# A change to a kernel

A Trainium2 kernel in Tile for eight cores. Each change is traced through the code before it is run; then its result is given, and at the end why.

## The inputs

From the reference program:

~~~python
D_MODEL = 1024
BATCH = 1
SEQ = 512
DEPTH = 1
D_MIX = D_MODEL
D_SSM = D_MIX // 2
D_FNO = D_MIX - D_SSM
SSM_GROUP = 16
N_SSM_GROUPS = D_SSM // SSM_GROUP
SSM_STATE = 64
N_FOURIER_GROUPS = 4
FOURIER_GROUP = D_FNO // N_FOURIER_GROUPS
DT_MIN = 1e-3
DT_MAX = 1e-1
PEER_HEADS = 8
PEER_NKEYS = 128
PEER_EXPERTS = PEER_NKEYS * PEER_NKEYS
PEER_TOPK = 16
PEER_QDIM = 256
PEER_HALF = PEER_QDIM // 2
PEER_BLOCK = 128
RMS_EPS = 1e-6
kernel_name = "hybrid_s5_fnet_peer_encoder_block"
~~~

The reference program's inputs, by name, type and shape, before any split over the cores:

~~~text
x: bfloat16 [1, 512, 1024]
norm1_g: bfloat16 [1, 1024]
w_in: bfloat16 [1, 1024, 1024]
ssm_a_re: bfloat16 [1, 2, 32, 64]
ssm_a_im: bfloat16 [1, 2, 32, 64]
ssm_log_step: bfloat16 [1, 2, 32]
ssm_b_re: bfloat16 [1, 2, 32, 64, 16]
ssm_b_im: bfloat16 [1, 2, 32, 64, 16]
ssm_c_re: bfloat16 [1, 2, 32, 16, 64]
ssm_c_im: bfloat16 [1, 2, 32, 16, 64]
ssm_d: bfloat16 [1, 32, 16]
w_glu: bfloat16 [1, 512, 512]
w_fourier: bfloat16 [1, 4, 128, 128]
w_out: bfloat16 [1, 1024, 1024]
norm2_g: bfloat16 [1, 1024]
w_query: bfloat16 [1, 1024, 2048]
sub_keys: bfloat16 [1, 8, 2, 128, 128]
expert_u: bfloat16 [1, 16384, 1024]
expert_v: bfloat16 [1, 16384, 1024]
final_g: bfloat16 [1024]
~~~

## The kernel

This version passes the check below. Parts that the changes do not touch are left out, as marked.

~~~python
import math
import ml_dtypes
import numpy as np
import concourse.bass as bass
from concourse import mybir
A = mybir.AluOpType
AF = mybir.ActivationFunctionType
BF = mybir.dt.bfloat16
F32 = mybir.dt.float32
U32 = mybir.dt.uint32
ET = mybir.EngineType
U16 = mybir.dt.uint16
PSUM = bass.MemoryType.PSUM
G8 = [list(range(8))]
ALL8 = ("core_a", "core_b", "hbm")
MAGIC = 12582912.0
NEG = -3.0e38
SEGS = [(0, 1, 16), (1, 1, 8), (2, 2, 5), (4, 4, 3), (8, 8, 1)]
NCAND = sum(n * m for _, n, m in SEGS)
def input_shard_spec():
    return {
        "ssm_a_re": (None, None, ALL8, None),
# ... lines 23 to 65 left out
def kernel(tc, ins, outs):
    nc = tc.nc
    V, P, S, T = nc.vector, nc.gpsimd, nc.scalar, nc.tensor
# ... lines 69 to 75 left out
    SIZE = {BF: 2, F32: 4, U32: 4}
    def bc(ap, dim, shape):
        return ap.unsqueeze(dim).to_broadcast(shape)
    def pe_t(o, i, idn):
        T.transpose(o, i, idn)
    with (
# ... lines 82 to 84 left out
        tc.tile_pool(name="ps", bufs=2, space=PSUM) as pp,
        tc.tile_pool(name="dr", bufs=1, space=bass.MemoryType.DRAM) as dp,
        tc.manual_schedule(engines={ET.PE, ET.Activation, ET.DVE, ET.Pool}),
    ):
        def ps_tp():
            return pp.tile([128, 1024], BF, name="tp", tag="tp")
        def ps_mm():
            return pp.tile([128, 512], F32, name="mm", tag="mm")
        def ps_acc(dt=F32):
            return pp.tile([128, 512 if dt == F32 else 1024], dt, name="acc", tag="acc", bufs=4)
        def warm(n):
            w_ = ps_acc()
            for _ in range(n):
                T.matmul(w_[:, 0:512], lhsT=ident, rhs=cbf[:, 0:512], start=True, stop=True)
        class Region:
            def __init__(self, off, size):
                self.off, self.end = off, off + size
                self.cur = off
            def tile(self, name, shape, dt=F32):
                n = SIZE[dt]
                for d in shape[1:]:
                    n *= d
                n = (n + 31) // 32 * 32
                assert self.cur + n <= self.end, (name, self.cur + n - self.end)
                t_ = sp.tile(shape, dt, name=name, offset=self.cur)
                self.cur += n
                return t_
            def sub(self, size):
                r = Region(self.cur, size)
                self.cur += size
                assert self.cur <= self.end
                return r
            def again(self):
                return Region(self.off, self.end - self.off)
        mem = Region(0, 207 * 1024 + 864)
        K = 1024
        cbf = mem.tile("cbf", [128, 752], BF)
        cf = mem.tile("cf", [128, 192])
        ck = mem.tile("ck", [128, 328], BF)
        ident = cbf[:, 0:128]
        ut_off = mem.cur
        UT = mem.tile("UT", [128, 8, 2048], BF)
        h2T = mem.tile("h2T", [128, 8, 64], BF)
        x2 = mem.tile("x2", [128, 512])
        gfin = mem.tile("gfin", [64, 256], BF)
        mhalf = mem.tile("mhalf", [128, 4])
        kiota = mem.tile("kiota", [128, 128], U32)
        rH, rV, rU, rQ, rS, rW, rG, rT, rX = (
            mem.sub(8 * K), mem.sub(32 * K), mem.sub(32 * K), mem.sub(36 * K), mem.sub(5 * K),
            mem.sub(16 * K), mem.sub(8 * K), mem.sub(8 * K), mem.sub(8 * K))
        rM = mem
        x2d = dp.tile([64, 1024], F32, name="x2d")
        bm = rH.tile("bm", [128, 4, 2, 2, 128], BF)
        cm = rH.tile("cm", [128, 4, 2, 2, 128], BF)
        xT = rV.tile("xT", [128, 4, 8, 128], BF)
        win_s = rV.tile("win_s", [128, 8, 64], BF)
        win_f = rV.tile("win_f", [128, 8, 128], BF)
        winT = rV.tile("winT", [128, 1024], BF)
        W = rV.tile("W", [128, 8, 192], BF)
        rWt = rV.sub(4 * 2304)
        wtmp = [rWt.tile(f"w{i}", [128, 4, 9, 16]) for i in range(4)]
        wc = rV.tile("wc", [128, 4, 2, 8, 16], BF)
        rVa = rV.sub(4 * K + 640)
        rVc = rQ.again()
        U = [rU.tile(f"U{i}", [128, 4, 1024], BF) for i in range(4)]
        wq = rS.tile("wq", [128, 8, 256], BF)
        sk = rS.tile("sk", [128, 2, 128], BF)
        skT = rS.tile("skT", [128, 2, 128], BF)
        wout = rW.tile("wout", [128, 8, 1024], BF)
        wglu = rG.tile("wglu", [64, 8, 512], BF)
        tab = rT.tile("tab", [128, 4, 2, 512], BF)
        x_sb = rX.tile("x_sb", [128, 4, 1024], BF)
        xown = rM.tile("xown", [128, 512], BF)
        rMr = rM.sub(3 * K + 512)
        rMt = rM.sub(2 * K)
        lsr = rM.tile("lsr", [128, 4], BF)
        are = rM.tile("are", [128, 4], BF)
        aim = rM.tile("aim", [128, 4], BF)
        br = rM.tile("br", [128, 2, 4, 16], BF)
        cl = rM.tile("cl", [128, 2, 2, 64], BF)
        dv = rM.tile("dv", [128, 4], BF)
        grow = rM.tile("grow", [16, 128], BF)
        g12 = rM.tile("g12", [128, 16], BF)
        g1, g2 = g12[:, 0:8], g12[:, 8:16]
        gf4 = rM.tile("gf4", [4, 256], BF)
        wf_raw = rM.tile("wf_raw", [128, 64], BF)
        ztab = rM.tile("ztab", [128, 2])
        for g in range(2):
            src = ins["ssm_log_step"][0].rearrange("d (q g) -> g d q", g=2)[g]
            (nc.scalar, nc.sync)[g].dma_start(
                out=lsr[g * 64:(g + 1) * 64, :].rearrange("p (d q) -> p d q", d=2),
                in_=bc(src, 0, [64, 2, 2]),
            )
        for eng, t_, nm in ((nc.sync, aim, "ssm_a_im"), (nc.gpsimd, are, "ssm_a_re")):
            eng.dma_start(
                out=t_[:].rearrange("p (d q) -> p d q", d=2),
                in_=ins[nm][0].rearrange("d (q g) p -> (g p) d q", g=2),
            )
        V.memset(ztab[:], 0.0)
# ... lines 184 to 186 left out
        for ri, nm in ((0, "ssm_b_re"), (1, "ssm_b_im")):
            nc.gpsimd.dma_start(
                out=br[:, ri].rearrange("p (d q) c -> p d q c", d=2),
                in_=ins[nm][0].rearrange("d (q g) p c -> (g p) d q c", g=2),
            )
        xv = x.rearrange("(c tau lo) d -> lo c tau d", tau=4, lo=2)
        def load_x(th_):
            for lo in range(2):
                nc.sync.dma_start(out=x_sb[lo * 64:(lo + 1) * 64, 2 * th_:2 * th_ + 2, :],
                                  in_=xv[lo][:, 2 * th_:2 * th_ + 2, :])
        nc.sync.dma_start(out=cbf[:], in_=cbf_d[:])
        load_x(0)
        for i, nm in enumerate(("norm1_g", "norm2_g")):
            nc.sync.dma_start(out=grow[8 * i:8 * i + 8, :], in_=ins[nm][0].rearrange("(a p) -> a p", p=128))
        pid = nc.sync.partition_id()
        w_in = ins["w_in"][0].rearrange("(a p) c -> p a c", p=128)
        gpair = nc.s_assert_within((pid >> 1) * 128 + 512, 512, 896,
                                   skip_runtime_bounds_check_because="pid < 8")
        nc.sync.dma_start(out=win_f[:], in_=w_in[:, :, bass.ds(gpair, 128)])
        nc.sync.dma_start(out=wf_raw[:], in_=ins["w_fourier"][0, 0])
        nc.sync.dma_start(out=win_s[:], in_=w_in[:, :, bass.ds(pid * 64, 64)])
        for ri, nm in ((0, "ssm_c_re"), (1, "ssm_c_im")):
            nc.sync.dma_start(out=cl[:, ri, 0, :], in_=ins[nm][0].rearrange("d g c p -> (d g c) p"))
        load_x(1)
        for g in range(2):
            nc.sync.dma_start(out=dv[g * 64:g * 64 + 16], in_=ins["ssm_d"][0].rearrange("g c -> c g"))
        for i in range(4):
            nc.sync.dma_start(out=tab[:, i], in_=tab_d[:, i])
        ue = ins["expert_u"][0].rearrange("(b i p) d -> b i p d", p=128, i=4)
        def after(dma, inst):
            tc.add_manual_dep(dma.ins, inst.ins.name,
                              mybir.DependencyInfo(mybir.DependencyClass.Sync, mybir.DependencyReason.DATA),
                              reason="keeps the DMA queues free for an exchange")
        def load_u(b, inst=None):
            for i in range(4):
                d_ = nc.sync.dma_start(out=U[b][:, i, :], in_=ue[b, i])
                if inst is not None:
                    after(d_, inst)
        load_u(0)
        load_u(1)
        nc.sync.dma_start(out=wglu[:], in_=ins["w_glu"][0].rearrange("(r p) c -> p r c", p=64))
        nc.sync.dma_start(out=cf[:], in_=cf_d[:])
        nc.sync.dma_start(out=gf4[:], in_=ins["final_g"].rearrange("(a n) -> a n", n=256))
        for r2_ in range(4):
            nc.sync.dma_start(out=wout[:, r2_ * 2:r2_ * 2 + 2, :],
                              in_=ins["w_out"][0].rearrange("(a p) c -> p a c", p=128)[:, r2_ * 2:r2_ * 2 + 2, :])
        for dh in range(2):
            nc.sync.dma_start(
                out=xown[dh * 64:(dh + 1) * 64, :],
                in_=x[bass.ds(pid * 64, 64), dh * 512:(dh + 1) * 512],
            )
        def ut(n):
            e, x = n // 2 * 2, n % 2
            tpu_ = ps_acc(BF)
            for a in range(4):
                for i in range(2):
                    pe_t(tpu_[:, (a * 2 + i) * 128:(a * 2 + i + 1) * 128],
                         U[e // 4][:, e % 4 + i, (x * 4 + a) * 128:(x * 4 + a + 1) * 128], ident)
            return lambda evac: evac(out=UT[:, 4 * x:4 * x + 4, e * 128:(e + 2) * 128], in_=tpu_[:].rearrange("p (a k) -> p a k", a=4))
        P.memset(mhalf[:], -0.5)
        epst = rM.tile("epst", [128, 1])
        P.memset(epst[:], 1e-6)
        st = rM.tile("st", [128, 4, 2, 64], BF)
# ... lines 250 to 252 left out
        step = rM.tile("step", [128, 4])
        ar = rM.tile("ar", [128, 4])
        at = rM.tile("at", [128, 4])
        den = rM.tile("den", [128, 2, 4])
        tm = rM.tile("tm", [128, 4])
        ari = rM.tile("ari", [128, 2, 4])
        kix = ck[:].rearrange("p (a k) -> p a k", a=4)
        mag = rM.tile("mag", [128, 4, 20])
        S.activation(step[:], lsr[:], AF.Exp)
        V.tensor_tensor(out=ar[:], in0=are[:], in1=step[:], op=A.mult)
        V.tensor_tensor(out=mag[:], in0=bc(ar[:], 2, [128, 4, 20]), in1=kix[:, :, 0:20], op=A.mult)
        V.scalar_tensor_tensor(out=at[:], in0=aim[:], scalar=1.0 / (2 * math.pi), in1=step[:],
                               op0=A.mult, op1=A.mult)
        S.activation(mag[:], mag[:], AF.Exp)
        S.activation(ztab[:, 1:2], ztab[:, 0:1], AF.Sin)
        def trig(reg, lo_, n):
            an = reg.tile(f"an{n}", [128, 2, 4, n])
            rnd = reg.tile(f"rnd{n}", [128, 2, 4, n])
            return (
                lambda e: e.tensor_tensor(out=an[:, 0], in0=bc(at[:], 2, [128, 4, n]),
                                          in1=kix[:, :, lo_:lo_ + n], op=A.mult),
                lambda e: e.tensor_scalar(out=an[:, 1], in0=an[:, 0], scalar1=0.25, scalar2=None, op0=A.add),
                lambda e: e.tensor_scalar(out=rnd[:], in0=an[:], scalar1=MAGIC, scalar2=MAGIC, op0=A.add,
                                          op1=A.subtract),
                lambda e: e.tensor_tensor(out=an[:], in0=an[:], in1=rnd[:], op=A.subtract),
                lambda dst: S.activation(dst[:], an[:], AF.Sin, scale=6.2831845),
            )
        trs = rM.tile("trs", [128, 2, 4, 18])
        trr = rMr.tile("trr", [128, 2, 4, 64])
# ... lines 282 to 286 left out
        V.tensor_tensor(out=den[:, 0], in0=are[:], in1=are[:], op=A.mult)
        V.tensor_tensor(out=tm[:], in0=aim[:], in1=aim[:], op=A.mult)
        ts_[1](V)
        V.tensor_tensor(out=den[:, 0], in0=den[:, 0], in1=tm[:], op=A.add)
# ... lines 291 to 294 left out
        V.tensor_tensor(out=ari[:, 0], in0=are[:], in1=den[:, 0], op=A.mult)
        V.tensor_tensor(out=ari[:, 1], in0=aim[:], in1=den[:, 0], op=A.mult)
        ss = rM.tile("ss", [128, 4])
        rst = rM.tile("rst", [128, 4])
        junk = rMt.again().tile("junk", [128, 1024], BF)
        def xt(tau, tpx):
            for a in range(8):
                pe_t(tpx[:, a * 128:(a + 1) * 128], x_sb[:, tau, a * 128:(a + 1) * 128], ident)
            return lambda e: e(out=xT[:, tau].rearrange("p a t -> p (a t)"), in_=tpx[:])
        def sq(tau):
            S.activation(junk[:], x_sb[:, tau, :], AF.Square, accum_out=ss[:, tau:tau + 1])
        warm(4)
        xev0 = xt(0, ps_acc(BF))
        xev1 = xt(1, ps_acc(BF))
        sq(0)
        sq(1)
        cw_ps = ps_mm()
        cw = rM.tile("cw", [128, 128], BF)
        tpg = ps_tp()
        pe_t(tpg[:, 0:16], grow[:], ident[0:16, 0:16])
        tpw = [ps_tp(), ps_acc(BF)]
        T.matmul(cw_ps[:, 0:64], lhsT=cbf[:, 128:256], rhs=wf_raw[:], start=True, stop=True)
        T.matmul(cw_ps[:, 64:128], lhsT=cbf[:, 256:384], rhs=wf_raw[:], start=True, stop=True)
        for a in range(8):
            pe_t(tpw[a // 4][:, a % 4 * 128:(a % 4 + 1) * 128], win_f[:, a, :], ident)
        S.copy(out=cw[:], in_=cw_ps[:, 0:128])
        S.copy(out=winT[:, 0:512], in_=tpw[0][:, 0:512])
        xev0(S.copy)
        xev1(S.copy)
        pw = rM.tile("pw", [128, 2, 4, 18])
        npw = rM.tile("npw", [128, 2, 4, 9])
        V.tensor_tensor(out=pw[:, 1], in0=mag[:, :, 0:18], in1=trs[:, 0], op=A.mult)
        V.tensor_tensor(out=pw[:, 0], in0=mag[:, :, 0:18], in1=trs[:, 1], op=A.mult)
        t1 = rM.tile("t1", [128, 4, 4])
        cc_ = rM.tile("cc_", [128, 3, 4])
        V.tensor_tensor(out=t1[:, 1], in0=pw[:, 1, :, 17], in1=ari[:, 1], op=A.mult)
        V.tensor_tensor(out=t1[:, 3], in0=pw[:, 1, :, 17], in1=ari[:, 0], op=A.mult)
        V.scalar_tensor_tensor(out=t1[:, 0], in0=pw[:, 0, :, 17], scalar=-1.0, in1=ari[:, 0], op0=A.add, op1=A.mult)
        V.scalar_tensor_tensor(out=t1[:, 2], in0=pw[:, 0, :, 17], scalar=-1.0, in1=ari[:, 1], op0=A.add, op1=A.mult)
        V.tensor_tensor(out=cc_[:, 0], in0=t1[:, 0], in1=t1[:, 1], op=A.add)
        V.tensor_tensor(out=cc_[:, 2], in0=t1[:, 3], in1=t1[:, 2], op=A.subtract)
        V.tensor_tensor(out=cc_[:, 1], in0=t1[:, 2], in1=t1[:, 3], op=A.subtract)
        bb = rM.tile("bb", [128, 2, 4, 16])
        tb = rM.tile("tb", [128, 2, 4, 16])
        V.tensor_tensor(out=bb[:], in0=br[:], in1=cc_[:, 0].unsqueeze(1).unsqueeze(3).to_broadcast([128, 2, 4, 16]),
                        op=A.mult)
        V.tensor_tensor(out=tb[:], in0=br[:, ::-1], in1=bc(cc_[:, 1:3], 3, [128, 2, 4, 16]), op=A.mult)
        V.tensor_scalar(out=npw[:], in0=pw[:, :, :, 0:9], scalar1=-1.0, scalar2=None, op0=A.mult)
        V.tensor_tensor(out=bb[:], in0=bb[:], in1=tb[:], op=A.add)
        def outer(eng, o, scal, mat, n):
            eng.tensor_tensor(
                out=o, in0=bc(scal, 3, [128, 4, n, 16]), in1=bc(mat, 2, [128, 4, n, 16]), op=A.mult
            )
# ... lines 348 to 352 left out
        V.tensor_copy(out=g12[:], in_=tpg[:, 0:16])
        P.tensor_tensor(out=W[:, :, 0:64], in0=win_s[:], in1=bc(g1, 2, [128, 8, 64]), op=A.mult)
        V.tensor_copy(out=winT[:, 512:1024], in_=tpw[1][:, 0:512])
        warm(2)
        w2ps = [ps_mm(), ps_acc()]
        for a in range(8):
            T.matmul(w2ps[a // 4][:, (a % 4) * 128:(a % 4 + 1) * 128], lhsT=winT[:, a * 128:(a + 1) * 128], rhs=cw[:],
                     start=True, stop=True)
        V.tensor_tensor(out=wc[:, :, 0], in0=w1, in1=w2, op=A.subtract)
        tr_[2](V)
        V.tensor_copy(out=cl[:, :, 1, :], in_=cl[:, :, 0, :])
        xev2 = xt(2, ps_tp())
        xev3 = xt(3, ps_acc(BF))
        tpc = ps_tp()
        for ri in range(2):
# ... lines 368 to 373 left out
        csel = rVb.tile("csel", [128, 2, 4, 16])
# ... lines 375 to 380 left out
        V.tensor_tensor(out=wc[:, :, 1], in0=w3, in1=w4, op=A.add)
        xev3(V.tensor_copy)
        sq(2)
        sq(3)
        V.tensor_scalar(out=rst[:], in0=ss[:], scalar1=1.0 / 1024, scalar2=1e-6, op0=A.mult, op1=A.add)
        clm = rVb.tile("clm", [128, 4, 2, 9, 16], BF)
        rV2 = Region(rU.off + 16 * K, 9 * K)
        v1, v2, v3, v4 = [rV2.tile(f"v{i}", [128, 4, 9, 16]) for i in range(4)]
        outer(P, v3[:], npw[:, 1], csel[:, 0], 9)
        P.tensor_tensor(out=rst[:], in0=rst[:], in1=mhalf[:], op=A.pow)
        outer(P, v4[:], npw[:, 0], csel[:, 1], 9)
        P.tensor_tensor(out=clm[:, :, 1], in0=v3[:], in1=v4[:], op=A.add)
        tr_[3](V)
        zs = rM.tile("zs", [128, 2, 2, 4, 16], BF)
        zc = rM.tile("zc", [128, 4, 128], BF)
        zps = [ps_mm(), ps_mm()]
        def z(tau):
            zp = zps[tau // 2][:, (tau % 2) * 192:(tau % 2) * 192 + 192]
            for a in range(8):
                T.matmul(zp, lhsT=xT[:, tau, a, :], rhs=W[:, a, :], start=a == 0, stop=a == 7)
        def zev(tau):
            zp = zps[tau // 2][:, (tau % 2) * 192:(tau % 2) * 192 + 192]
            V.tensor_scalar(out=zs[:, :, :, tau, :], in0=zp[:, 0:64].rearrange("p (q g c) -> p q g c", q=2, g=2),
                            scalar1=rst[:, tau:tau + 1], scalar2=None, op0=A.mult)
        def zcev(tau):
            zp = zps[tau // 2][:, (tau % 2) * 192:(tau % 2) * 192 + 192]
            S.activation(zc[:, tau, :], zp[:, 64:192], AF.Copy, scale=rst[:, tau:tau + 1])
        def bmt(g):
            tpp = ps_tp()
            sl = slice(g * 64, (g + 1) * 64)
            for i in range(16):
                dq, ri, lo = i // 4, (i // 2) % 2, i % 2
                pe_t(tpp[sl, i * 64:(i + 1) * 64],
                     wc[sl, dq, ri, lo * 4:lo * 4 + 4, :].rearrange("p t c -> p (t c)"), ident[sl, sl])
            src = tpp[sl, :].rearrange("p (a k) -> p a k", k=64)
            dst = bm[sl, :, :, :, sl].rearrange("p a r l k -> p (a r l) k")
            if g:
                V.tensor_copy(out=dst, in_=src)
            else:
                S.copy(out=dst, in_=src)
        z(0)
        z(1)
        outer(V, v1[:], pw[:, 0, :, 0:9], csel[:, 0], 9)
        zev(0)
        zev(1)
        bmt(0)
# ... lines 427 to 433 left out
        for tau in range(4):
            zcev(tau)
        S.activation(ztab[:, 1:2], ztab[:, 0:1], AF.Gelu)
        ut(0)(S.copy)
        cosr = trr[:, 1]
        sinr = trr[:, 0]
        rXa = rX.again()
        p1, p2, ws, rbc = [rXa.tile(nm, [128, 4, 2, 64]) for nm in ("p1", "p2", "ws", "rbc")]
        tpu = ps_tp()
        for q in range(2):
            pe_t(tpu[:, q * 128:(q + 1) * 128], zs[:, q].rearrange("p g t c -> p (g t c)"), ident)
        ut1 = ut(1)
        uT = rM.tile("uT", [128, 2, 2, 64], BF)
        V.tensor_copy(out=uT[:].rearrange("p q l c -> p (q l c)"), in_=tpu[:, 0:256])
# ... lines 448 to 450 left out
        bbh = rM.tile("bbh", [128, 2, 4, 16], BF)
        V.tensor_copy(out=bbh[:], in_=bb[:])
        dgd = rM.tile("dgd", [128, 2, 16], BF)
        for g in range(2):
            d64, d16 = slice(g * 64, g * 64 + 64), slice(g * 64, g * 64 + 16)
            V.tensor_tensor(out=dgd[d64], in0=bc(ident[d64, d16], 1, [64, 2, 16]),
                            in1=bc(dv[d64].rearrange("p (q g) -> p g q", g=2)[:, g], 2, [64, 2, 16]), op=A.mult)
        xps = ps_mm()
        for d in range(2):
            for q in range(2):
                for ri in range(2):
                    dq = 2 * d + q
                    o = xps[:, (dq * 2 + ri) * 64:(dq * 2 + ri) * 64 + 64]
                    for lo in range(2):
                        r = uT[:, q, lo, :] if d == 0 else uT[:, q, lo, ::-1]
                        T.matmul(o, lhsT=bm[:, dq, ri, lo, :], rhs=r, start=lo == 0, stop=lo == 1)
        fps = ps_mm()
        def four(tau):
            for cs in range(2):
                T.matmul(fps[64:128, :], lhsT=zc[:, tau, cs * 64:(cs + 1) * 64], rhs=tab[:, tau, cs, :],
                         start=tau == 0 and cs == 0, stop=tau == 3 and cs == 1)
        four(0)
        kps = [ps_acc(), ps_acc()]
        for g in range(4):
            q, g2_ = g % 2, g // 2
            if g == 2:
                four(1)
            sl = slice(g2_ * 64, (g2_ + 1) * 64)
            def lh(d, ri):
                return bbh[sl, ri, 2 * d + q, :]
            def rh(d, ri, k0, k1):
                return clm[sl, 2 * d + q, ri, k0:k1, :].rearrange("p k c -> p (k c)")
            o = kps[g2_][0:16, q * 256:q * 256 + 240]
            for ri in range(2):
# ... lines 485 to 492 left out
        kb = rVb.tile("kb", [16, 4, 240], BF)
        for g in range(2):
            S.copy(out=kb[:, 2 * g:2 * g + 2], in_=kps[g][0:16, :].rearrange("p (q l) -> p q l", q=2)[:, :, 0:240])
            if g == 0:
                ut1(S.copy)
        for g in range(2):
            for d in range(2):
# ... lines 500 to 505 left out
        ysb = rWm.tile("ysb", [64, 8, 4, 16], BF)
        mix = rWm.tile("mix", [128, 8, 64], BF)
        mixT = rWm.tile("mixT", [128, 8, 64], BF)
        tt_ = rMt.again().tile("tt_", [128, 2, 2, 2, 128], BF)
        tps = [ps_acc(), ps_acc()]
        for g in range(2):
            for q in range(2):
# ... lines 513 to 515 left out
                        blk = g * 4 + tau
                        w0 = (7 - 2 * tau - lo) * 16
                        T.matmul(tps[q][:, col:col + 128],
                                 lhsT=cbf[0:16, 384 + 112 - blk * 16:384 + 240 - blk * 16],
                                 rhs=kb[:, 2 * g + q, w0:w0 + 128],
                                 start=tau == 0, stop=tau == 3)
        four(2)
        four(3)
        for q in range(2):
            S.copy(out=tt_[:, q].rearrange("p l g k -> p (l g k)"), in_=tps[q][:])
        xv4 = xps[:].rearrange("p (a r n) -> p a r n", a=4, r=2)
        cosb = bc(cosr, 2, [128, 4, 2, 64])
        V.tensor_tensor(out=p1[:], in0=xv4, in1=cosb, op=A.mult)
        V.tensor_tensor(out=p2[:, :, 0, :], in0=xv4[:, :, 1, :], in1=sinr, op=A.mult)
        V.scalar_tensor_tensor(out=p2[:, :, 1, :], in0=xv4[:, :, 0, :], scalar=-1.0, in1=sinr,
                               op0=A.mult, op1=A.mult)
        V.tensor_tensor(out=p1[:], in0=p1[:], in1=p2[:], op=A.add)
        V.tensor_tensor_scan(out=ws[:].rearrange("p a r n -> p (a r n)"),
                             data0=rbc[:].rearrange("p a r n -> p (a r n)"),
                             data1=p1[:].rearrange("p a r n -> p (a r n)"),
                             initial=0.0, op0=A.mult, op1=A.add)
        q1 = p1
        q2 = p2
        V.tensor_tensor(out=q1[:], in0=ws[:], in1=cosb, op=A.mult)
        V.scalar_tensor_tensor(out=q2[:, :, 0, :], in0=ws[:, :, 1, :], scalar=-1.0, in1=sinr,
                               op0=A.mult, op1=A.mult)
        P.tensor_tensor(out=q2[:, :, 1, :], in0=ws[:, :, 0, :], in1=sinr, op=A.mult)
        V.tensor_tensor(out=st[:, 0:2, :, 1:64].rearrange("p a r n -> p (a r) n"),
                        in0=q1[:, 0:2, :, 0:63].rearrange("p a r n -> p (a r) n"),
                        in1=q2[:, 0:2, :, 0:63].rearrange("p a r n -> p (a r) n"), op=A.add)
        V.tensor_tensor(out=st[:, 2:4, :, 62::-1].rearrange("p a r n -> p (a r) n"),
                        in0=q1[:, 2:4, :, 0:63].rearrange("p a r n -> p (a r) n"),
                        in1=q2[:, 2:4, :, 0:63].rearrange("p a r n -> p (a r) n"), op=A.add)
        S.activation(mix[64:128].rearrange("p s t -> p (s t)"), fps[64:128, :], AF.Copy)
        ut(2)(S.copy)
        yps = [ps_mm(), ps_acc()]
        for q in range(2):
            o = yps[q][0:64, 0:256]
            for d in range(2):
                for ri in range(2):
                    T.matmul(o, lhsT=st[:, 2 * d + q, ri, :],
                             rhs=cm[:, 2 * d + q, ri].rearrange("p g k -> p (g k)"),
                             start=d == 0 and ri == 0, stop=False)
        for q in range(2):
            o = yps[q][0:64, 0:256]
            for lo in range(2):
                T.matmul(o, lhsT=uT[:, q, lo, :], rhs=tt_[:, q, lo].rearrange("p g k -> p (g k)"),
                         start=False, stop=lo == 1)
            S.activation(ysb[:, :, 2 * q:2 * q + 2, :].rearrange("p t g c -> p g t c"),
                         o.rearrange("p (g t c) -> p g t c", g=2, t=8), AF.Gelu)
        tpy = [ps_tp(), ps_tp()]
        for t in range(8):
            pe_t(tpy[t // 4][0:64, t % 4 * 64:(t % 4 + 1) * 64], ysb[:, t].rearrange("p g c -> p (g c)"), ident[0:64, 0:64])
        mixv = mix[0:64].rearrange("p s (c t) -> p s c t", t=8)
        S.copy(out=mixv[:, :, :, 0:4], in_=tpy[0][0:64, 0:256].rearrange("p (t s c) -> p s c t", t=4, s=8))
        V.tensor_copy(out=mixv[:, :, :, 4:8],
                               in_=tpy[1][0:64, 0:256].rearrange("p (t s c) -> p s c t", t=4, s=8))
        with tc.collective(replica_groups=G8, shared_outs=[mixT[:]], sems=1) as cc:
            (sem,) = cc.sems
            n = cc.remote_dma_broadcast_einops(mixT[:], mix[:], remote_sem=sem, rearrange="R p S f -> S p R f")
            cc.wait_inc(sem, n, acquire=[mixT[:]])
        ut(3)(V.tensor_copy)
        ut(4)(S.copy)
        ut(5)(V.tensor_copy)
        ut(6)(S.copy)
        e1dep = P.iota(kiota[:], pattern=[[1, 128]], base=0, channel_multiplier=0)
        after(nc.sync.dma_start(out=wq[:], in_=ins["w_query"][0].rearrange("(a p) c -> p a c", p=128)), e1dep)
        after(nc.sync.dma_start(out=sk[:], in_=ins["sub_keys"][0, 0].rearrange("b k d -> k b d")), e1dep)
        load_u(2, e1dep)
        load_u(3, e1dep)
        rMr2 = rMr.again()
        sg = rMr2.tile("sg", [128, 4, 64], BF)
        y2 = rMr2.tile("y2", [128, 4, 64], BF)
        f2 = rMr2.tile("f2", [128, 4, 64], BF)
        for g in range(2):
            gs = slice(g * 64, g * 64 + 64)
            V.tensor_copy(out=y2[gs], in_=mixT[0:64, g::2, :])
            P.tensor_copy(out=f2[gs], in_=mixT[64:128, g::2, :])
        gps = ps_mm()
        for j in range(4):
            for r in range(8):
# ... lines 597 to 599 left out
        V.tensor_scalar(out=sg[:], in0=sg[:], scalar1=0.5, scalar2=0.5, op0=A.mult, op1=A.add)
        V.tensor_tensor(out=y2[:], in0=sg[:], in1=y2[:], op=A.mult)
        ops = [ps_mm(), ps_acc()]
        def proj(src, c0, nh):
            for j in range(4):
                for dh in range(2):
                    n0 = dh * 512 + nh * 256
                    T.matmul(ops[nh][dh * 64:(dh + 1) * 64, 0:256], lhsT=src[:, j, :],
                             rhs=wout[:, c0 + j, n0:n0 + 256], start=c0 + j == 4, stop=c0 + j == 3)
        proj(f2, 4, 0)
# ... lines 610 to 612 left out
        s2 = rM.tile("s2", [128, 2])
        jk2 = rMr2.tile("jk2", [128, 512], BF)
        for nh in range(2):
            ns = slice(nh * 256, nh * 256 + 256)
            V.tensor_tensor(out=x2[:, ns], in0=ops[nh][:, 0:256], in1=xown[:, ns], op=A.add)
            S.activation(jk2[:, ns], x2[:, ns], AF.Square, accum_out=s2[:, nh:nh + 1])
        ut(7)(S.copy)
        ut(8)(S.copy)
        sps = ps_mm()
        for nh in range(2):
            T.matmul(sps[:, 0:1], lhsT=cf[:, 0:128], rhs=s2[:, nh:nh + 1], start=nh == 0, stop=nh == 1)
        r2 = rM.tile("r2", [128, 1])
        V.tensor_scalar(out=r2[:], in0=sps[:, 0:1], scalar1=1e-6, scalar2=None, op0=A.add)
        ut(9)(S.copy)
        ut(10)(S.copy)
        P.tensor_tensor(out=r2[:], in0=r2[:], in1=mhalf[:, 0:1], op=A.pow)
        h2n = rMr2.tile("h2n", [128, 512], BF)
        rHa = rH.again()
        h2x = [rHa.tile(f"h2x{i}", [128, 8, 4, 64], BF) for i in range(2)]
        def h2a(a):
            return h2x[a % 4 // 2][:, :, a // 4 * 2 + a % 2, :]
        h2Tv = h2T[:].rearrange("p (i h j) t -> p i h j t", i=2, h=2)
        V.tensor_scalar(out=h2n[:], in0=x2[:], scalar1=r2[:], scalar2=None, op0=A.mult)
        tph = [ps_tp(), ps_tp()]
        for j in range(4):
# ... lines 638 to 643 left out
        with tc.collective(replica_groups=G8, shared_outs=[h2x[0][:], h2x[1][:]], sems=2) as cc:
            ns = [cc.remote_dma_broadcast_einops(
                h2x[i][:].rearrange("p r a t -> p r (a t)"), h2Tv[:, i].rearrange("p h j t -> p (h j t)"),
                remote_sem=cc.sems[i], repeat="R p f -> S p R f") for i in range(2)]
            for i in range(2):
                cc.wait_inc(cc.sems[i], ns[i], acquire=[h2x[i][:]])
        ut(11)(S.copy)
        ut(12)(V.tensor_copy)
        ut(13)(S.copy)
        ut(14)(V.tensor_copy)
        ut(15)(S.copy)
        for dh in range(2):
            after(nc.sync.dma_start(out=x2d[:, dh * 512:(dh + 1) * 512], in_=x2[dh * 64:(dh + 1) * 64, :]), h2dep)
        Vs = Region(rV.off, 32 * K).tile("Vs", [128, 16, 1024], BF)
        ve = ins["expert_v"][0].rearrange("(i p) d -> i p d", p=128)
        for i in range(16):
            after(nc.sync.dma_start(out=Vs[:, i, :], in_=ve[i]), h2dep)
        tps_ = ps_tp()
        for b in range(2):
            pe_t(tps_[:, b * 128:(b + 1) * 128], sk[:, b, :], ident)
        V.tensor_copy(out=skT[:].rearrange("p b k -> p (b k)"), in_=tps_[:, 0:256])
        gfp = ps_mm()
        T.matmul(gfp[0:64, 0:256], lhsT=cbf[0:4, 624:688], rhs=gf4[:], start=True, stop=True)
        S.copy(out=gfin[:], in_=gfp[0:64, 0:256])
        qT = rX.again().tile("qT", [128, 2, 512], BF)
        qps = [ps_mm(), ps_mm()]
        aord = (0, 1, 4, 5, 2, 3, 6, 7)
        for i in range(2):
            for b in range(2):
                for a in aord[4 * i:4 * i + 4]:
                    T.matmul(qps[b][:].rearrange("p (r t) -> p r t", r=8), lhsT=wq[:, a, b * 128:(b + 1) * 128],
                             rhs=h2a(a), start=a == 0, stop=a == 7)
        V.tensor_copy(out=qT[:, 0, :], in_=qps[0][:])
        S.copy(out=qT[:, 1, :], in_=qps[1][:])
        scp = [ps_acc(), ps_acc()]
        for m in range(4):
            for b in range(2):
                c0 = (m % 2 * 2 + b) * 128
                T.matmul(scp[m // 2][:, c0:c0 + 128], lhsT=qT[:, b, m * 128:(m + 1) * 128], rhs=skT[:, b, :],
                         start=True, stop=True)
        iot = rS.again().tile("iot", [128, 128, 16], BF)
        P.iota(iot[:], pattern=[[1, 128], [0, 16]], base=0, channel_multiplier=0,
               allow_small_or_imprecise_dtypes=True)
        rUa = rU.again()
        ga = rUa.tile("ga", [128, 16, 512], BF)
        def pre(e):
            pps = ps_mm()
            for a in range(8):
                T.matmul(pps[:].rearrange("p (r t) -> p r t", r=8), lhsT=UT[:, a, e * 128:(e + 1) * 128],
                         rhs=h2a(a), start=a == 0, stop=a == 7)
            S.activation(ga[:, e, :], pps[:], AF.Gelu)
        rLt = Region(rW.off, 32 * K)
        def lt(name, shape, dt=F32):
            return rLt.tile(name, shape, dt)
        E = lt("E", [128, 8, 128])
        M = lt("M", [128, 4, 2, 16])
        E2 = lt("E2", [128, 8, 128])
        for half in range(2):
            V.scalar_tensor_tensor(
# ... lines 703 to 705 left out
                op0=A.bitwise_and, op1=A.bitwise_or)
        def top16(n, dst, src, tmp, low):
            for i in range(n):
                V.max(dst(i)[:, 0:8], src(i))
            for i in range(n):
                V.match_replace(tmp(i), dst(i)[:, 0:8], src(i), low)
            for i in range(n):
                V.max(dst(i)[:, 8:16], tmp(i))
        for g0 in (0, 4):
            top16(4, lambda i: M[:, (g0 + i) // 2, i % 2, :], lambda i: E[:, g0 + i, :],
                  lambda i: E2[:, g0 + i, :], NEG)
        iu = lt("iu", [128, 4, 16], U32)
        ju = lt("ju", [128, 4, 16], U32)
        C = lt("C", [128, 4, NCAND])
        C2 = lt("C2", [128, 4, NCAND])
        PL = lt("PL", [128, 4, NCAND], U32)
        V.tensor_scalar(out=iu[:], in0=M[:, :, 0, :].bitcast(U32), scalar1=127, scalar2=22,
                        op0=A.bitwise_and, op1=A.logical_shift_left)
        V.tensor_scalar(out=ju[:], in0=M[:, :, 1, :].bitcast(U32), scalar1=127, scalar2=15,
                        op0=A.bitwise_and, op1=A.logical_shift_left)
        V.tensor_scalar(out=iu[:], in0=iu[:], scalar1=1 << 29, scalar2=None, op0=A.bitwise_or)
        off = 0
        for a0, na, nb in SEGS:
            sl = slice(off, off + na * nb)
            V.tensor_tensor(out=C[:, :, sl].rearrange("p h (a b) -> p h a b", b=nb),
                            in0=bc(M[:, :, 0, a0:a0 + na], 3, [128, 4, na, nb]),
                            in1=bc(M[:, :, 1, 0:nb], 2, [128, 4, na, nb]), op=A.add)
            V.tensor_tensor(out=PL[:, :, sl].rearrange("p h (a b) -> p h a b", b=nb),
                            in0=bc(iu[:, :, a0:a0 + na], 3, [128, 4, na, nb]),
                            in1=bc(ju[:, :, 0:nb], 2, [128, 4, na, nb]), op=A.bitwise_or)
            off += na * nb
        TT = lt("TT", [128, 4, 16])
        top16(4, lambda i: TT[:, i, :], lambda i: C[:, i, :], lambda i: C2[:, i, :], NEG)
        cs_ = [128, 4, NCAND]
        dd = lt("dd", cs_)
        mk = lt("mk", cs_)
        th = lt("th", cs_)
        dn = lt("dn", cs_)
        V.tensor_tensor(out=dd[:], in0=C[:], in1=TT[:, :, 0:1].to_broadcast(cs_), op=A.subtract)
        for e in range(4):
            pre(e)
        S.activation(ztab[:, 1:2], ztab[:, 0:1], AF.Exp)
        S.activation(th[:], dd[:], AF.Exp)
        S.activation(ztab[:, 1:2], ztab[:, 0:1], AF.Gelu)
        V.tensor_tensor(out=mk[:], in0=C[:], in1=TT[:, :, 15:16].to_broadcast(cs_), op=A.is_ge)
        V.tensor_tensor(out=dn[:], in0=th[:], in1=mk[:], op=A.mult)
        Z = lt("Z", [128, 4])
        V.tensor_reduce(out=Z[:], in_=dn[:], axis=mybir.AxisListType.X, op=A.add)
        V.reciprocal(Z[:], Z[:])
        gb = lt("gb", cs_, BF)
        V.tensor_tensor(out=gb[:], in0=dn[:], in1=bc(Z[:], 2, cs_), op=A.mult)
        gu = lt("gu", cs_, U32)
        V.tensor_copy(out=gu[:], in_=gb[:].bitcast(U16))
        V.tensor_tensor(out=PL[:], in0=PL[:], in1=gu[:], op=A.bitwise_or)
        PM = lt("PM", cs_)
        V.tensor_tensor(out=PM[:], in0=PL[:].bitcast(F32), in1=mk[:], op=A.mult)
        L = lt("L", [128, 4, 16])
        top16(4, lambda i: L[:, i, :], lambda i: PM[:, i, :], lambda i: C2[:, i, :], 0.0)
        lu = lt("lu", [128, 3, 64], U32)
        Lu = L[:].bitcast(U32).rearrange("p h k -> p (h k)")
        V.tensor_scalar(out=lu[:, 0], in0=Lu, scalar1=22, scalar2=127, op0=A.logical_shift_right,
                        op1=A.bitwise_and)
        V.tensor_scalar(out=lu[:, 1], in0=Lu, scalar1=15, scalar2=127, op0=A.logical_shift_right,
                        op1=A.bitwise_and)
        V.tensor_scalar(out=lu[:, 2], in0=Lu, scalar1=0x7FFF, scalar2=None, op0=A.bitwise_and)
        lb = lt("lb", [128, 3, 64], BF)
        V.tensor_copy(out=lb[:, 0:2], in_=lu[:, 0:2])
        V.tensor_copy(out=lb[:, 2].bitcast(U16), in_=lu[:, 2])
        KT = lt("KT", [128, 3, 64], BF)
        for e in range(4, 7):
            pre(e)
        lbv = lb[:].rearrange("p c (m k) -> p c m k", m=4)
        KL = lt("KL", [16, 8, 3, 64], BF)
        for mp in range(2):
            tpl = ps_tp()
            for m2 in range(2):
                for c in range(3):
                    o = (m2 * 3 + c) * 128
                    pe_t(tpl[0:16, o:o + 128], lbv[:, c, mp * 2 + m2, :], ident)
            (S.copy if mp else V.tensor_copy)(
                out=KL[:, mp * 4:mp * 4 + 4].rearrange("k (m s) c t -> k m c s t", m=2),
                in_=tpl[0:16, 0:768].rearrange("k (m c s t) -> k m c s t", m=2, c=3, s=2))
        with tc.collective(replica_groups=G8, shared_outs=[KT[:]], sems=1) as cc:
# ... lines 789 to 792 left out
            cc.wait_inc(sem, n, acquire=[KT[:]])
        pre(7)
        pre(8)
        pre(9)
        act = rUa.tile("act", [128, 4, 16, 128], BF)
        rQa = rQ.again()
        rXb = rX.again()
        ob2 = [lt("ob0", [128, 128, 16], BF), lt("ob1", [128, 128, 16], BF)]
        oa = rX.again().tile("oa", [128, 128, 16], BF)
        og = [Region(rX.off + 4 * K, 4 * K).tile("og0", [128, 128, 16], BF), rQa.tile("og1", [128, 128, 16], BF)]
        shp = [128, 128, 16]
        gr = []
        gs_ = [rQa.tile(f"gs{k}", [128, 128, 16], BF) for k in range(4)]
        def hot(k):
            ob = ob2[k % 2]
            ts = slice(k * 16, (k + 1) * 16)
            V.tensor_tensor(out=ob[:], in0=bc(KT[:, 1, ts], 1, shp), in1=iot[:], op=A.is_equal)
            V.tensor_tensor(out=oa[:], in0=bc(KT[:, 0, ts], 1, shp), in1=iot[:], op=A.is_equal)
            V.tensor_tensor(out=og[k % 2][:], in0=oa[:], in1=bc(KT[:, 2, ts], 1, shp), op=A.mult)
        def gmm(k, half):
            ob = ob2[k % 2]
            for t4 in (half, 2 + half):
                if t4 < 2:
                    gp = ps_acc()[:].rearrange("p (t i) -> p t i", t=4)
                else:
                    gp = pp.tile([128, 4, 128], F32, name="gp", tag="tp")[:]
                for t in range(4):
                    T.matmul(gp[:, t, :], lhsT=ob[:, :, t4 * 4 + t], rhs=og[k % 2][:, :, t4 * 4 + t],
                             start=True, stop=True)
                S.copy(out=gs_[k][:, :, t4 * 4:t4 * 4 + 4], in_=gp.rearrange("p t i -> p i t"))
        def gsend(k):
            g_ = rQa.tile(f"gr{k}", [128, 8, 256], BF)
            gr.append(g_)
            with tc.collective(replica_groups=G8, shared_outs=[g_[:]], sems=1) as cc:
                (sem,) = cc.sems
                n = cc.remote_dma_broadcast_einops(
                    g_[:], gs_[k][:].rearrange("p (s i) t -> p s (i t)", s=8), remote_sem=sem,
                    rearrange="R p S f -> S p R f")
                cc.wait_inc(sem, n, acquire=[g_[:]])
        def gate_mul(k, e4):
            es = slice(e4 * 4, e4 * 4 + 4)
            V.tensor_tensor(
                out=act[:, k, es].rearrange("p i (r t) -> p i r t", r=8),
                in0=ga[:, es].rearrange("p i (r t) -> p i r t", r=8)[:, :, :, k * 16:(k + 1) * 16],
                in1=gr[k][:].rearrange("p r (i t) -> p i r t", i=16)[:, es], op=A.mult)
        def gates(k):
            gmm(k, 0)
            gmm(k, 1)
            gsend(k)
        hot(0)
        hot(1)
        pre(10)
        gates(0)
        hot(2)
        pre(11)
        pre(12)
        gates(1)
        hot(3)
        pre(13)
        gates(2)
        pre(14)
        pre(15)
        gates(3)
        for k in range(4):
            for e4 in range(4):
                gate_mul(k, e4)
        rR = rMr.again()
        rE = Region(ut_off, 32 * K)
        parts = [rE.tile(f"part{k}", [128, 1024], BF) for k in range(4)]
        fo_all = [rE.tile(f"fo{k}", [64, 8, 256], BF) for k in range(4)]
        x2f = rE.tile("x2f", [64, 4, 256])
        rF = [rE.sub(1600), rE.sub(1600)]
        red = [rR.tile(f"red{k}", [64, 256], BF) for k in range(4)]
        nc.sync.dma_start(out=x2f[:], in_=x2d[:].rearrange("(k h) (a n) -> (h a) k n", h=16, n=256))
        def vmm(k, vps, e0, e1):
            for e in range(e0, e1):
                for dh in range(2):
                    T.matmul(vps[dh][:], lhsT=act[:, k, e, :],
                             rhs=Vs[:, e, dh * 512:(dh + 1) * 512], start=e == 0, stop=e == 15)
        def reduce_out(k, vps):
            part = parts[k]
            S.copy(out=part[:, 0:512], in_=vps[0][:])
            V.tensor_copy(out=part[:, 512:1024], in_=vps[1][:])
            with tc.collective(replica_groups=G8, shared_outs=[red[k][:]], shared_ins=[part[:]], sems=1) as cc:
                (sem,) = cc.sems
                n = cc.remote_dma_broadcast_einops(
                    red[k][:], part[:], remote_sem=sem, reduce="R (S h) (a n) -> S (h a) n",
                    op=A.add, sizes={"h": 16, "a": 4})
                cc.wait_inc(sem, n, acquire=[red[k][:]], acquire_for_writing=[part[:]])
        def final(k):
            sm = rF[k % 2].again()
            xo = sm.tile(f"xo{k}", [64, 256], F32)
            s3 = sm.tile(f"s3{k}", [64, 1], F32)
            r3 = sm.tile(f"r3{k}", [64, 1], F32)
            fo = sm.tile(f"fo_{k}", [64, 256], BF)
            V.tensor_tensor(out=xo[:], in0=x2f[:, k, :], in1=red[k][:], op=A.add)
            V.scalar_tensor_tensor(out=fo[:], in0=xo[:], scalar=1.0, in1=xo[:], op0=A.mult, op1=A.mult,
                                   accum_out=s3[:])
            fps_ = ps_mm()
            T.matmul(fps_[0:64, 0:1], lhsT=cf[0:64, 128:192], rhs=s3[:], start=True, stop=True)
            S.activation(r3[:], fps_[0:64, 0:1], AF.Sqrt, bias=epst[0:64, :])
# ... lines 894 to 912 left out
~~~

## The check

Each version is built for the chip and then run in the instruction-level simulator with its race detector on. The run must end, and the outputs must be finite and agree with the reference within bounds. A version can fail by a data race, a semaphore race, a deadlock, NaN or inf, wrong values, a read of memory that it has not written, or a refusal by the build. The simulator fills memory that was never written with NaN and refuses most reads of bytes that still belong to an earlier tile. Tile gives a tile its slot at its first write; tiles of one tag take their slots in the order in which the code first writes them, while other ready work may be reordered; a deadlock over slots is found when the kernel is built. The race detector takes semaphore waits and drains, with what follows from them, as order. Queue order serves between TensorE's matmuls and transposes, except in the row-tile case below; on another engine it does not order a compute instruction's write after an earlier compute instruction's read, whatever the distance. It also counts as data races, when nothing orders them, two engines on one PSUM bank and 32-partition quadrant, reads included; two matmuls from different row tiles of one tiling mode into one bank and quadrant; and two Pool instructions in which different Q7 cores both read or both write the same 16 partitions, the cores being counted from each operand's start partition. A wait on an engine's compute instruction covers its earlier compute instructions. Most reads of SBUF or PSUM bytes last written under another tensor's name are refused, padding included.

## Change 1, to the kernel above

~~~diff
--- before.py
+++ after.py
@@ -217,8 +217,8 @@
             tc.add_manual_dep(dma.ins, inst.ins.name,
                               mybir.DependencyInfo(mybir.DependencyClass.Sync, mybir.DependencyReason.DATA),
                               reason="keeps the DMA queues free for an exchange")
-        def load_u(b, inst=None):
-            for i in range(4):
+        def load_u(b, inst=None, i0=0, i1=4):
+            for i in range(i0, i1):
                 d_ = nc.sync.dma_start(out=U[b][:, i, :], in_=ue[b, i])
                 if inst is not None:
                     after(d_, inst)
@@ -235,6 +235,8 @@
                 out=xown[dh * 64:(dh + 1) * 64, :],
                 in_=x[bass.ds(pid * 64, 64), dh * 512:(dh + 1) * 512],
             )
+        nc.sync.dma_start(out=sk[:], in_=ins["sub_keys"][0, 0].rearrange("b k d -> k b d"))
+        load_u(2, None, 0, 1)
         def ut(n):
             e, x = n // 2 * 2, n % 2
             tpu_ = ps_acc(BF)
@@ -414,10 +416,7 @@
                      wc[sl, dq, ri, lo * 4:lo * 4 + 4, :].rearrange("p t c -> p (t c)"), ident[sl, sl])
             src = tpp[sl, :].rearrange("p (a k) -> p a k", k=64)
             dst = bm[sl, :, :, :, sl].rearrange("p a r l k -> p (a r l) k")
-            if g:
-                V.tensor_copy(out=dst, in_=src)
-            else:
-                S.copy(out=dst, in_=src)
+            S.copy(out=dst, in_=src)
         z(0)
         z(1)
         outer(V, v1[:], pw[:, 0, :, 0:9], csel[:, 0], 9)
@@ -519,8 +518,6 @@
                                  lhsT=cbf[0:16, 384 + 112 - blk * 16:384 + 240 - blk * 16],
                                  rhs=kb[:, 2 * g + q, w0:w0 + 128],
                                  start=tau == 0, stop=tau == 3)
-        four(2)
-        four(3)
         for q in range(2):
             S.copy(out=tt_[:, q].rearrange("p l g k -> p (l g k)"), in_=tps[q][:])
         xv4 = xps[:].rearrange("p (a r n) -> p a r n", a=4, r=2)
@@ -546,8 +543,7 @@
         V.tensor_tensor(out=st[:, 2:4, :, 62::-1].rearrange("p a r n -> p (a r) n"),
                         in0=q1[:, 2:4, :, 0:63].rearrange("p a r n -> p (a r) n"),
                         in1=q2[:, 2:4, :, 0:63].rearrange("p a r n -> p (a r) n"), op=A.add)
-        S.activation(mix[64:128].rearrange("p s t -> p (s t)"), fps[64:128, :], AF.Copy)
-        ut(2)(S.copy)
+        four(2)
         yps = [ps_mm(), ps_acc()]
         for q in range(2):
             o = yps[q][0:64, 0:256]
@@ -563,6 +559,8 @@
                          start=False, stop=lo == 1)
             S.activation(ysb[:, :, 2 * q:2 * q + 2, :].rearrange("p t g c -> p g t c"),
                          o.rearrange("p (g t c) -> p g t c", g=2, t=8), AF.Gelu)
+        four(3)
+        S.activation(mix[64:128].rearrange("p s t -> p (s t)"), fps[64:128, :], AF.Copy)
         tpy = [ps_tp(), ps_tp()]
         for t in range(8):
             pe_t(tpy[t // 4][0:64, t % 4 * 64:(t % 4 + 1) * 64], ysb[:, t].rearrange("p g c -> p (g c)"), ident[0:64, 0:64])
@@ -574,14 +572,12 @@
             (sem,) = cc.sems
             n = cc.remote_dma_broadcast_einops(mixT[:], mix[:], remote_sem=sem, rearrange="R p S f -> S p R f")
             cc.wait_inc(sem, n, acquire=[mixT[:]])
-        ut(3)(V.tensor_copy)
-        ut(4)(S.copy)
-        ut(5)(V.tensor_copy)
-        ut(6)(S.copy)
+        ut(2)(V.tensor_copy)
+        ut(3)(S.copy)
+        ut(4)(V.tensor_copy)
         e1dep = P.iota(kiota[:], pattern=[[1, 128]], base=0, channel_multiplier=0)
         after(nc.sync.dma_start(out=wq[:], in_=ins["w_query"][0].rearrange("(a p) c -> p a c", p=128)), e1dep)
-        after(nc.sync.dma_start(out=sk[:], in_=ins["sub_keys"][0, 0].rearrange("b k d -> k b d")), e1dep)
-        load_u(2, e1dep)
+        load_u(2, e1dep, 1)
         load_u(3, e1dep)
         rMr2 = rMr.again()
         sg = rMr2.tile("sg", [128, 4, 64], BF)
@@ -616,15 +612,14 @@
             ns = slice(nh * 256, nh * 256 + 256)
             V.tensor_tensor(out=x2[:, ns], in0=ops[nh][:, 0:256], in1=xown[:, ns], op=A.add)
             S.activation(jk2[:, ns], x2[:, ns], AF.Square, accum_out=s2[:, nh:nh + 1])
-        ut(7)(S.copy)
-        ut(8)(S.copy)
         sps = ps_mm()
         for nh in range(2):
+            ut(5 + nh)((V.tensor_copy, S.copy)[nh])
             T.matmul(sps[:, 0:1], lhsT=cf[:, 0:128], rhs=s2[:, nh:nh + 1], start=nh == 0, stop=nh == 1)
         r2 = rM.tile("r2", [128, 1])
         V.tensor_scalar(out=r2[:], in0=sps[:, 0:1], scalar1=1e-6, scalar2=None, op0=A.add)
-        ut(9)(S.copy)
-        ut(10)(S.copy)
+        ut(7)(S.copy)
+        ut(8)(S.copy)
         P.tensor_tensor(out=r2[:], in0=r2[:], in1=mhalf[:, 0:1], op=A.pow)
         h2n = rMr2.tile("h2n", [128, 512], BF)
         rHa = rH.again()
@@ -647,11 +642,8 @@
                 remote_sem=cc.sems[i], repeat="R p f -> S p R f") for i in range(2)]
             for i in range(2):
                 cc.wait_inc(cc.sems[i], ns[i], acquire=[h2x[i][:]])
-        ut(11)(S.copy)
-        ut(12)(V.tensor_copy)
-        ut(13)(S.copy)
-        ut(14)(V.tensor_copy)
-        ut(15)(S.copy)
+        for n in range(9, 15):
+            ut(n)((S.copy, V.tensor_copy)[n % 2 ^ 1])
         for dh in range(2):
             after(nc.sync.dma_start(out=x2d[:, dh * 512:(dh + 1) * 512], in_=x2[dh * 64:(dh + 1) * 64, :]), h2dep)
         Vs = Region(rV.off, 32 * K).tile("Vs", [128, 16, 1024], BF)
@@ -675,6 +667,7 @@
                              rhs=h2a(a), start=a == 0, stop=a == 7)
         V.tensor_copy(out=qT[:, 0, :], in_=qps[0][:])
         S.copy(out=qT[:, 1, :], in_=qps[1][:])
+        ut(15)(S.copy)
         scp = [ps_acc(), ps_acc()]
         for m in range(4):
             for b in range(2):
@@ -686,12 +679,14 @@
                allow_small_or_imprecise_dtypes=True)
         rUa = rU.again()
         ga = rUa.tile("ga", [128, 16, 512], BF)
-        def pre(e):
-            pps = ps_mm()
+        def pre_mm(e):
+            pps = ps_acc() if e in (4, 5) else ps_mm()
             for a in range(8):
                 T.matmul(pps[:].rearrange("p (r t) -> p r t", r=8), lhsT=UT[:, a, e * 128:(e + 1) * 128],
                          rhs=h2a(a), start=a == 0, stop=a == 7)
-            S.activation(ga[:, e, :], pps[:], AF.Gelu)
+            return lambda: S.activation(ga[:, e, :], pps[:], AF.Gelu)
+        def pre(e):
+            pre_mm(e)()
         rLt = Region(rW.off, 32 * K)
         def lt(name, shape, dt=F32):
             return rLt.tile(name, shape, dt)
@@ -742,11 +737,13 @@
         th = lt("th", cs_)
         dn = lt("dn", cs_)
         V.tensor_tensor(out=dd[:], in0=C[:], in1=TT[:, :, 0:1].to_broadcast(cs_), op=A.subtract)
-        for e in range(4):
+        for e in range(3):
             pre(e)
         S.activation(ztab[:, 1:2], ztab[:, 0:1], AF.Exp)
         S.activation(th[:], dd[:], AF.Exp)
         S.activation(ztab[:, 1:2], ztab[:, 0:1], AF.Gelu)
+        for e in range(3, 7):
+            pre(e)
         V.tensor_tensor(out=mk[:], in0=C[:], in1=TT[:, :, 15:16].to_broadcast(cs_), op=A.is_ge)
         V.tensor_tensor(out=dn[:], in0=th[:], in1=mk[:], op=A.mult)
         Z = lt("Z", [128, 4])
@@ -772,8 +769,6 @@
         V.tensor_copy(out=lb[:, 0:2], in_=lu[:, 0:2])
         V.tensor_copy(out=lb[:, 2].bitcast(U16), in_=lu[:, 2])
         KT = lt("KT", [128, 3, 64], BF)
-        for e in range(4, 7):
-            pre(e)
         lbv = lb[:].rearrange("p c (m k) -> p c m k", m=4)
         KL = lt("KL", [16, 8, 3, 64], BF)
         for mp in range(2):
~~~

### Trace

1. Hunks in order.
- `load_u` gains `i0`, `i1`; defaults keep 0..4.
- Early block: `sk` load, and `load_u(2, None, 0, 1)`, which writes `U[2][:, 0, :]` with no manual dependency. Touches `rS` and `rU`.
- `bmt`: both halves evacuate on ScalarE.
- `four(2)` moves to just before `yps`; `four(3)` and the copy of `fps` into `mix[64:128]` move after the `yps` loop. Tag `mm`.
- `ut(2)`..`ut(15)` are redistributed. Tag `acc`, tile `UT`.
- The late `sk` load goes; the late U2 load becomes `load_u(2, e1dep, 1)`.
- `pre` is split into `pre_mm` and an evacuation; e = 4, 5 use `acc`; `pre(3)`..`pre(6)` move up behind the softmax Exp.

2. `load_u` trips. Early: b=2, range(0,1), so one DMA `U[2][:, 0, :] <- ue[2, 0]`. Late: range(1,4), so i = 1, 2, 3. Blocks 0, 1 and 3 still get i = 0..3. Every row block of U is loaded once, so coverage is complete.

3. Bytes of the early U2 write. `U = [rU.tile(f"U{i}", [128, 4, 1024], BF) for i in range(4)]`: each is 4*1024*2 = 8192 B. Relative to `rU.off`: U0 at 0..8191, U1 at 8192..16383, U2 at 16384..24575, U3 at 24576..32767. Slice i=0 of U2 covers 16384..18431.
Does anything else live there between this load and the reads of U2? `rV2 = Region(rU.off + 16 * K, 9 * K)` starts at exactly 16384. `v1, v2, v3, v4 = [rV2.tile(f"v{i}", [128, 4, 9, 16]) ...]` are F32: 4*9*16*4 = 2304 B each, four of them 9216 B = 9 K. So v1 is 16384..18687, v2 18688..20991, v3 20992..23295, v4 23296..25599. All of U2 lies under v1..v4, and U3's first 1 KiB too. The diff leaves `rV2` alone. The overlap is real.

4. Order of first writes. In the earlier version U2 and U3 were first written by loads behind `e1dep`, the `P.iota(kiota...)` after the mix collective, by which time v1..v4 had been used for `clm`. Now U2 is first written in the opening DMA block, ahead of `outer(P, v3[:], npw[:, 1], csel[:, 0], 9)`, `outer(P, v4[:], ...)` and `outer(V, v1[:], pw[:, 0, :, 0:9], csel[:, 0], 9)`.
Could the early DMA be pushed behind the v tiles instead? It has `inst=None`, so `after` is not called; its source is an input; U2's range has no earlier printed occupant. SP is not in the manual list `{PE, Activation, DVE, Pool}`, but the DMA is ready at once, while v3 needs `npw` and `csel`, which come out of Exp, Sin, several VectorE steps and a PE transpose. A schedule that keeps ready work in priority order gives U2 the bytes first.

5. Who frees U2? Its release depends on all of its accessors. The readers are in `ut(n)`: `e = n // 2 * 2`, `U[e // 4][:, e % 4 + i, ...]`. n=8: e=8, U[2] slices 0, 1. n=9: the same slices, other columns. n=10, 11: e=10, U[2] slices 2, 3. n=7: e=6, U[1]. n=12: e=12, U[3]. So U2 lives until the transposes of `ut(11)`, in the `for n in range(9, 15)` loop after the h2 collective. It also has the writes i = 1..3, which wait for `e1dep`.

6. Follow the wait. The first write of v3 is on Pool, a manually ordered engine. It needs 20992..23295, held by U2 until `ut(11)` has run on PE. `e1dep` is a Pool instruction after v3 in the same queue, so it cannot pass. The rest of U2 is loaded only after `e1dep`; `ut(10)` and `ut(11)` need that load. PE likewise reaches `ut(8)` only through `kps` (reads `clm`), `yps`, `mixT` and the h2 exchange. `clm[:, :, 1]` is v3+v4. The cycle closes: v3 waits for U2's release, U2's release waits for `ut(11)`, and `ut(11)` waits for `clm` and for `e1dep` behind v3. No other slot is available, since every SBUF tile here has one slot, at a fixed `offset=`.

7. What if offsets gave no ownership wait, only byte dependencies? Then v1's F32 values overwrite 16384..18431 and `ut(8)` reads U2 slice 0 after bytes last written as v1; nothing reloads slice 0, as the late call starts at i=1. That would give wrong values, or NaN or inf. Neither reading leaves a good result, and the release rule points to the former.

8. `sk` early. `rS` holds wq 4096, sk 512, skT 512 = 5 K; `iot = rS.again()` is written later than the last read of `sk`. The printed lines show no earlier occupant of `rS`, so this one closes.

9. `bmt` on ScalarE for g=1: reads PSUM, writes SBUF bf16, legal. It only moves the read to another queue.

10. `fps` held longer. `mm` has 2 slots: xps, fps, then `yps[0]`. `yps[0]` takes xps's slot, freed by the `p1`, `p2` reads on VectorE, which do not depend on `four(2)`. fps is released by the `mix` copy after `four(3)`; the next `mm`, `gps`, follows it. The accumulation starts at tau=0, cs=0 and stops at tau=3, cs=1, in a bank of its own; the interposed matmuls go to other banks. No cycle.

11. `ut` coverage: 0, 1 early; 2, 3, 4 after the exchange; 5, 6 inside the `sps` loop; 7, 8; 9..14; 15. Each once. In the `sps` loop the transposes write an `acc` bank, not the `sps` bank, so the open group keeps its bits. `n` in the new loop is rebound later before its use in a collective; `ns` is consumed before.

12. `pre_mm(4)` and `pre_mm(5)` take `acc` after `scp`, whose readers fill E well before; [128, 512] F32 is one bank. The ordering th then `pre(3)`..`pre(6)` gives PE and ScalarE no reverse dependency. Closed.

13. Weighing. The one fault is the early `load_u(2, None, 0, 1)` into bytes that v1..v4 still have to use. With release on the last accessor and in-order Pool and PE queues it forms a slot cycle that the build should report. Second choice is the wrong values, or NaN or inf, of step 7, only if fixed-offset tiles do not wait for each other's release. A deadlock is forecast.

Verdict before the run: it deadlocks (chance of passing: 3 in 100).

### Result

The version deadlocked.

~~~text
concourse.bass_interp.DeadlockException: Deadlock detected!
Tile v2_362 (needed by I-364, InstTensorTensor from kernel.py::347) is waiting for a slot of tag 'offset=101792 bytes=2304 bufs=1 align_bytes=32' of pool 'sb' (bufs=1); live tiles on the bytes of that tag's free slots: U2_128.
Tile v0_360 (needed by I-389, InstTensorTensor from kernel.py::347) is waiting for a slot of tag 'offset=97184 bytes=2304 bufs=1 align_bytes=32' of pool 'sb' (bufs=1); live tiles on the bytes of that tag's free slots: U2_128.
If tiles on the same bytes must be live at the same time, give one of them other bytes, for example with offset= or a larger ring window.
Core 0, ins I-365, InstTensorTensor from kernel.py::392 deadlocked waiting for instruction I-364, InstTensorTensor from kernel.py::347 to start in instruction I-365
Core 0, ins I-366, InstTensorTensor from kernel.py::347 deadlocked waiting for instruction I-365, InstTensorTensor from kernel.py::392 to start in instruction I-366
Core 0, ins I-367, InstTensorTensor from kernel.py::394 deadlocked waiting for instruction I-364, InstTensorTensor from kernel.py::347 to complete in instruction I-367
Core 0, ins I-367, InstTensorTensor from kernel.py::394 deadlocked waiting for instruction I-366, InstTensorTensor from kernel.py::347 to complete in instruction I-367
Core 0, ins I-390, InstTensorScalarPtr from kernel.py::405 deadlocked waiting for instruction I-365, InstTensorTensor from kernel.py::392 to complete in instruction I-390
Core 0, ins I-390, InstTensorScalarPtr from kernel.py::405 deadlocked waiting for instruction I-389, InstTensorTensor from kernel.py::347 to start in instruction I-390
Core 0, ins I-391, InstTensorScalarPtr from kernel.py::405 deadlocked waiting for instruction I-365, InstTensorTensor from kernel.py::392 to complete in instruction I-391
Core 0, ins I-391, InstTensorScalarPtr from kernel.py::405 deadlocked waiting for instruction I-390, InstTensorScalarPtr from kernel.py::405 to start in instruction I-391
[cut]
~~~

## Trying a fix

Step 6 found it: U2_128 holds the slots that v2_362 (offset 101792, I-364) and v0_360 (offset 97184, I-389) need. A repair must give the early row block a tile of its own and start `rV2` past it, at 18 K, over blocks loaded behind `e1dep`.

~~~diff
--- before.py
+++ after.py
@@ -147,5 +147,5 @@
         rVa = rV.sub(4 * K + 640)
         rVc = rQ.again()
-        U = [rU.tile(f"U{i}", [128, 4, 1024], BF) for i in range(4)]
+        U = [rU.tile(f"U{i}", [128, 1024], BF) for i in range(16)]
         wq = rS.tile("wq", [128, 8, 256], BF)
         sk = rS.tile("sk", [128, 2, 128], BF)
@@ -220,5 +220,5 @@
         def load_u(b, inst=None, i0=0, i1=4):
             for i in range(i0, i1):
-                d_ = nc.sync.dma_start(out=U[b][:, i, :], in_=ue[b, i])
+                d_ = nc.sync.dma_start(out=U[4 * b + i][:], in_=ue[b, i])
                 if inst is not None:
                     after(d_, inst)
@@ -244,5 +244,5 @@
                 for i in range(2):
                     pe_t(tpu_[:, (a * 2 + i) * 128:(a * 2 + i + 1) * 128],
-                         U[e // 4][:, e % 4 + i, (x * 4 + a) * 128:(x * 4 + a + 1) * 128], ident)
+                         U[e + i][:, (x * 4 + a) * 128:(x * 4 + a + 1) * 128], ident)
             return lambda evac: evac(out=UT[:, 4 * x:4 * x + 4, e * 128:(e + 2) * 128], in_=tpu_[:].rearrange("p (a k) -> p a k", a=4))
         P.memset(mhalf[:], -0.5)
@@ -387,5 +387,5 @@
         V.tensor_scalar(out=rst[:], in0=ss[:], scalar1=1.0 / 1024, scalar2=1e-6, op0=A.mult, op1=A.add)
         clm = rVb.tile("clm", [128, 4, 2, 9, 16], BF)
-        rV2 = Region(rU.off + 16 * K, 9 * K)
+        rV2 = Region(rU.off + 18 * K, 9 * K)
         v1, v2, v3, v4 = [rV2.tile(f"v{i}", [128, 4, 9, 16]) for i in range(4)]
         outer(P, v3[:], npw[:, 1], csel[:, 0], 9)
~~~

Sixteen tiles of 2 K fill the same 32 K of `rU`. The early block ends at 18 K; the four temporaries take 18 K to 27 K, where every load follows `e1dep`. The new risks are a left-out tile between 25 K and 27 K and a left-out use of the old `U` shape; the deadlock may also have hidden a later fault. The printed uses all fit, so a pass is likely. Chance of passing: 85 in 100.

The patched version passed the check.

The pass confirms that the slot cycle is gone and that no fault lay hidden behind it in the simulator; the patched version was not run on a chip. The patch cures the fault and gives up nothing of the change: the early row block is still loaded early. "A repair must give the early row block a tile of its own" is too strong, since moving `rV2` off all of U2's bytes would break the cycle too.

## Why change 1 failed

The deciding rule is that a tile's bytes are free only when every accessor of the earlier tile is done. That is Tile's release rule, and it counts the whole tile: one block written early claims all four, including the three whose loads wait for `e1dep`.

The starting kernel has the same `rV2` line. There `load_u(2, e1dep)` stands after the v tiles' first writes in the code, so Tile gives them the bytes first and U2 waits for their last use.

On a chip. The build stops while the instructions are being ordered, so no program exists and nothing reaches a chip.

The trace in hindsight. The forecast was right, by the true cause. Steps 3 to 6 decided it.

One clause of step 6 is false: "PE likewise reaches `ut(8)` only through ... the h2 exchange". After the change `ut(8)` stands straight after the first `r2` computation, before that exchange. Only `ut(9)` onward follows it in the code. The cycle does not need the clause. Step 1 is also wrong that `pre(3)` moves up: it stood before the softmax Exp and moves down behind it, while only `pre(4)`..`pre(6)` move up. The cycle does not touch this.

The result settles the doubt of step 4, since U2 was live first, and that of step 7: tiles with `offset=` do wait for the release. In the patched version the v tiles still share bytes with five row blocks, but each block is a tile of its own and is first written behind `e1dep`. The early block shares none. Steps 4, 8 and 10 leaned on printed lines only, with parts left out between them.

To carry over. When a load is moved earlier, or loses the dependency that delayed it, list every tile laid by fixed offset on the bytes of the whole tile that it writes into, not only on the slice loaded. Then check, for each of those that the code first writes after the load, whether the loaded tile's last accessor can run before that write.
